# A change to a kernel

A Trainium2 kernel in raw Bass. Each change is traced through the code before it is run; then its result is given, and at the end why.

## The inputs

From the reference program:

~~~python
D_MODEL = 1024
BATCH = 1
SEQ = 512
DEPTH = 2
N_A_LAYERS = DEPTH // 2
N_B_LAYERS = DEPTH - N_A_LAYERS
MLSTM_HEADS = 8
MLSTM_QK_DIM = D_MODEL // 2 // MLSTM_HEADS
MLSTM_V_DIM = D_MODEL // MLSTM_HEADS
MLSTM_CHUNK = 64
MLSTM_SPLITS = [MLSTM_HEADS * MLSTM_QK_DIM, MLSTM_HEADS * MLSTM_QK_DIM, MLSTM_HEADS * MLSTM_V_DIM,
                MLSTM_HEADS * MLSTM_V_DIM, MLSTM_HEADS, MLSTM_HEADS]
MLSTM_IN = sum(MLSTM_SPLITS)
FOX_HEADS = 16
FOX_HEAD_DIM = D_MODEL // FOX_HEADS
FOX_BLOCK = 128
D_FF = 2816
CONV_WIDTH = 3
EPS = 1e-6
GRID_W = 64
CTX_LEN = 256
CHUNK = 128
A_GROUPS = 4
A_W = D_MODEL // 2
A_GROUP_DIM = A_W // A_GROUPS
B_HEAD_DIM = 64
B_W = D_MODEL // 2
B_HEADS = B_W // B_HEAD_DIM
WIN_H = 8
WIN_W = 16
MIX_IN = 2 * A_W + 3 * B_W
MIX_OUT = A_W + B_W
CONV_K = 31
CONV_W = D_MODEL
FFN = 4 * D_MODEL
N_EVEN = (DEPTH + 1) // 2
N_ODD = DEPTH // 2
NEG = -1e30
_drawn_inputs = setup_inputs
def setup_inputs(seed=0):
    out = dict(first_inputs(seed))
    for name, value in second_inputs(seed + 1).items():
        if name != "x":
            out[name + "_2"] = value
    return out
def setup_inputs(seed=0):
    import zlib
    import numpy as np
    out = dict(_drawn_inputs(seed))
    spreads = {}
    factors = {'ctx_2': 7.063,
     'c_ctx_2': 3.069,
     'norm_g_2': 3.366,
     'ln_v_g_2': 8.0,
     'b_sp_2': 7.914,
     'rpb_2': 64.0,
     'b_pw1_2': 35.934,
     'b_dw_2': 26.412,
     'ln_c_g_2': 41.724,
     'ln_c_b_2': 64.0,
     'b_pw2_2': 64.0}
    for name, (base, spread) in spreads.items():
        noise = np.random.default_rng([zlib.crc32(name.encode()), seed]).standard_normal(out[name].shape)
        drawn = base * np.exp(spread * noise) if base else spread * noise
        out[name] = __import__('jax').numpy.asarray(drawn.astype(out[name].dtype))
    for name, factor in factors.items():
        out[name] = (out[name] * factor).astype(out[name].dtype)
    return out
~~~

## The kernel

This version passes the check below. Parts that the changes do not touch are left out, as marked.

~~~python
from contextlib import ExitStack
import concourse.bass as bass
from concourse import mybir
ALU = mybir.AluOpType
ACT = mybir.ActivationFunctionType
AX = mybir.AxisListType
F32 = mybir.dt.float32
F32R = mybir.dt.float32r
P = 128
T = 512
TB = T // P
D = 1024
DT = D // P
CTX = 256
EPS = 1e-6
NEG = -1e30
FF1 = 2816
FF1_T = FF1 // P
FF2 = 4096
SLOTS = 4
KC = 4
# ... lines 22 to 27 stand in the diff
    ("norm_mix_pre", 16), ("norm_mix_post", 16), ("norm_ffn_pre", 16), ("norm_ffn_post", 16),
    ("mlstm_norm", 8), ("kv_norm", 8), ("ffn_conv_w", 264), ("ffn_conv_b", 88), ("norm_g_2", 32),
    ("ln_v_g_2", 4), ("b_pw1_2", 16), ("w_dw_2", 248), ("b_dw_2", 8), ("ln_c_g_2", 8), ("ln_c_b_2", 8),
    ("b_pw2_2", 8), ("final_g_2", 8), ("b_mod_2", 96), ("c_2", 8), ("c_ctx_2", 8), ("b_sp_2", 4),
]
ROW = {}
_n = 0
for _name, _rows in VECTORS:
    ROW[_name] = _n
    _n += _rows
VROWS = _n
VBLOCKS = -(-VROWS // P)
def vector_dmas():
    found = []
    for name, count in VECTORS:
        n = 0
        while n < count:
            r = ROW[name] + n
# ... lines 46 to 50 left out
def linear_plan():
# ... lines 52 to 68 left out
    plan, c, g = {}, 0, 0
    for name, n, k in stages:
        plan[name] = dict(name=name, groups=n, ktiles=k, chunk=c, group=g)
# ... lines 72 to 81 left out
HIDDEN = {"f0": 0, "f1": 22, "s0": 44, "s1": 60}
def build(nc, a, out, consts):
    plan, chunks = linear_plan()
    with ExitStack() as ctx:
        arena = ctx.enter_context(nc.sbuf_tensor("arena", [P, 212736 // 4], F32))
        origin = 16512
        def at(name, offset, shape, dt=F32):
            return nc.alloc_sbuf_tensor_at(name, shape, dt, offset=origin + offset)
        def sem(name):
            return ctx.enter_context(nc.semaphore(name))
        K = 1024
        X = at("X", 0, [P, DT, T])
        Y = at("Y", 16 * K, [P, DT, T])
        H_hi = at("H_hi", 32 * K, [P, DT, T], F32R)
        H_lo = at("H_lo", 48 * K, [P, DT, T], F32R)
# ... lines 97 to 104 left out
        VT = at("VT", 184 * K, [P, VBLOCKS * P])
        S = at("S", 188 * K, [P, 4, T])
        SQ = at("SQ", 196 * K, [P, 2, T])
# ... lines 108 to 116 left out
        ident = small("ident", [P, P])
# ... lines 118 to 152 left out
        xK = at("xK", 112 * K, [P, DT, T])
        xV = at("xV", 128 * K, [P, TB, D])
        xQ = at("xQ", 144 * K, [P, DT, T])
# ... lines 156 to 167 left out
        ct = at("ct", 24 * K, [P, DT, CTX])
# ... lines 169 to 171 left out
        cK = at("cK", 128 * K, [P, 4, CTX])
        cV = at("cV", 132 * K, [P, 2, 512])
        nQ = at("nQ", 136 * K, [P, 4, T])
        tbias = at("tbias", 144 * K, [P, 8, 14, 64])
        tb_head = at("tb_head", 172 * K, [P, 14 * 64])
        nPT1 = at("nPT1", 188 * K, [P, 6, T])
# ... lines 178 to 184 stand in the diff
        hi_done = sem("hi_done")
        lo_done = sem("lo_done")
        chunk_used = sem("chunk_used")
        freed_a = sem("freed_a")
        freed_d = sem("freed_d")
        h_ready = sem("h_ready")
# ... lines 191 to 225 left out
        hid_l = sem("hid_l")
        row_a = sem("row_a")
        row_d = sem("row_d")
        row_t = sem("row_t")
        row_c = sem("row_c")
        ml = {k: sem(f"ml_{k}") for k in ("stg", "dg", "bc", "n0", "n1", "s", "e", "p", "num", "sq", "ss", "st",
                                          "y", "nar")}
# ... lines 233 to 243 stand in the diff
            TOKENS += [(d["t"], 4), (d["m"], 4), (d["pt"], 2), (d["e"], 2), (d["o"], 2), (d["y"], 1)]
        done = sem("done")
        block = ctx.enter_context(nc.Block())
        vt = lambda name, t: VT[:, ROW[name] + t:ROW[name] + t + 1]
        by = {}
        read_a = read_d = 0
        for name, st in plan.items():
# ... lines 251 to 253 left out
            if name[0] == "f" and "up" in name or name in ("n_out", "p_1", "p_2"):
                kind = "D"
            st["by"] = kind
            st["freed"] = read_a if kind == "A" else read_d
            if kind == "A":
                read_a += st["groups"]
            else:
                read_d += st["groups"]
            st["totals"] = (read_a, read_d)
        order = list(plan)
        for prev, name in zip([None] + order, order):
            plan[name]["before"] = plan[prev]["totals"] if prev else (0, 0)
        used_after = lambda name: 4 + 2 * (plan[name]["group"] + plan[name]["groups"])
        ident4 = ident[:].unsqueeze(1).to_broadcast([P, TB, P])
        def h_ready_wait(eng, name, t):
            eng.wait_ge(h_ready, READY[name] + t + 1)
        def fill_act(act, name, ready, shift, after, n=T):
            if after:
                act.wait_ge(chunk_used, after)
            for t in range(DT):
                h_ready_wait(act, name, t)
                if shift:
                    ins = act.activation(H_hi[:, t, 0:n], S[:, t % 4, 0:n], ACT.Identity, bias=shift(t))
                else:
                    ins = act.activation(H_hi[:, t, 0:n], S[:, t % 4, 0:n], ACT.Copy)
                ins.then_inc(h_hi, 1)
        def fill_dve(dve, name, produce, shift, after, n=T):
            def low(t):
                dve.wait_ge(h_hi, FILL[name] + t + 1)
                if shift:
                    ins = dve.scalar_tensor_tensor(H_lo[:, t, 0:n], S[:, t % 4, 0:n], shift(t), H_hi[:, t, 0:n],
                                                   ALU.add, ALU.subtract)
                else:
                    ins = dve.tensor_tensor(H_lo[:, t, 0:n], S[:, t % 4, 0:n], H_hi[:, t, 0:n], ALU.subtract)
                ins.then_inc(h_lo, 1)
            if after:
                dve.wait_ge(chunk_used, after)
            for t in range(DT):
                if FILL[name] + t - 3 > 0:
                    dve.wait_ge(h_lo, FILL[name] + t - 3)
                produce(t, S[:, t % 4, 0:n]).then_inc(h_ready, 1)
# ... lines 295 to 297 left out
        def split_act(act, name, ready, src):
            for t in range(DT):
                ready(t)
                act.activation(H_hi[:, t, :], src[:, t, :], ACT.Copy).then_inc(h_hi, 1)
        def split_dve(dve, name, src):
            for t in range(DT):
                dve.wait_ge(h_hi, FILL[name] + t + 1)
                dve.tensor_tensor(H_lo[:, t, :], src[:, t, :], H_hi[:, t, :], ALU.subtract).then_inc(h_lo, 1)
# ... lines 306 to 317 left out
        def norm_dve(dve, name, blocks=TB):
# ... lines 319 to 324 left out
            dve.tensor_tensor(Dg[:, 0:blocks, :], ident[:].unsqueeze(1).to_broadcast([P, blocks, P]),
                              rs[:, 0:blocks].unsqueeze(2).to_broadcast([P, blocks, P]), ALU.mult).then_inc(n_dg, 1)
            dve.wait_ge(n_bc, i + 1)
            return M[:, 1, 0:blocks * P]
        def pre_dve(dve, name, src, gain, shift, after, blocks=TB):
# ... lines 330 to 333 left out
        def residual_dve(dve, name, gain):
            row = norm_dve(dve, name)
            b = RESIDS[name]
            def add(t):
                dve.wait_ge(r_t, b - 8 + t + 1)
                dve.tensor_tensor(X[:, t, :], X[:, t, :], S[:, t % 4, :], ALU.add).then_inc(x_ready, 1)
            for t in range(DT):
                if t >= 4:
                    dve.wait_ge(x_ready, b + t - 3)
                dve.scalar_tensor_tensor(S[:, t % 4, :], Y[:, t, :], gain(t), row, ALU.mult, ALU.mult).then_inc(r_t, 1)
                if t:
                    add(t - 1)
            add(7)
        def split_hi(act, chunk, i, j):
            act.wait_ge(raw_landed[j], i * 32 + 32 * (chunk // 4 + 1))
            act.wait_ge(chunk_used, i * 4 + (chunk + j + 1))
            act.activation(w_hi[:, j, :], raw[:, j, :], ACT.Copy).then_inc(hi_done, 1)
# ... lines 351 to 357 stand in the diff
                    if more:
                        split(eng, st["chunk"] + 4, i, 2 * p)
                        split(eng, st["chunk"] + 4, i, 2 * p + 1)
                    if evacuate:
                        eng.wait_ge(chunk_used, i * 4 + (2 * st["group"] + 2 * p + 6))
                        evacuate(i, p, i * 2 + p)
            n = st["groups"] // 2
# ... lines 365 to 370 stand in the diff
        def two(tile, g):
            return tile[:, ds(g * 2, 2), :]
        def gate_weights_act(act, n):
            act.wait_ge(g_dma, 32 if n == 0 else 48)
            act.activation(gw_hi[:], gw_raw[:], ACT.Copy).then_inc(g_hi, 1)
        def gate_weights_dve(dve, n):
            dve.wait_ge(g_hi, n + 1)
            dve.tensor_tensor(gw_lo[:], gw_raw[:], gw_hi[:], ALU.subtract).then_inc(g_lo, 1)
        def ffn1_act(act, layer):
            base = HIDDEN[f"f{layer}"]
            cw = ROW["ffn_conv_w"] + 132 * layer
            cb = ROW["ffn_conv_b"] + 44 * layer
            for part in range(3):
                def up(i, p, g):
                    u = g + (base + 8 * part)
                    act.wait_ge(hid_l, g + (base + 8 * part) + 1)
                    for h in range(2):
                        t = g + (8 * part + 22 * h)
                        act.activation(S[:, h, :], G[:, 2 * p + h, :], ACT.Identity, bias=VT[:, ds(t + cb, 1)],
                                       scale=VT[:, ds(t + (cw + 88), 1)]).then_inc(f_a, 1)
                    act.wait_ge(f_d, u * 3 + 2)
                    act.activation(S[:, 2, :], S[:, 0, :], ACT.Gelu_apprx_tanh).then_inc(f_g, 1)
                    act.wait_ge(f_m, u + 1)
                    act.activation(hid_hi[:, ds(g, 1), :], S[:, 3:4, :], ACT.Copy).then_inc(hid_h, 1)
                groups(act, f"f{layer}_up{part}", split_hi, up)
                def down(i, p, g):
                    act.activation(two(Y, g), G[:, 2 * p:2 * p + 2, :], ACT.Copy).then_inc(freed_a, 1)
                groups(act, f"f{layer}_down{part}", split_hi, down if part == 0 else None)
        def ffn1_dve(dve, layer):
            base = HIDDEN[f"f{layer}"]
            cw = ROW["ffn_conv_w"] + 132 * layer
            for part in range(3):
                freed = plan[f"f{layer}_up{part}"]["freed"]
                def up(i, p, g):
                    u = g + (base + 8 * part)
                    def tap(h, j):
                        w = VT[:, ds(g + (8 * part + 22 * h + cw + 44 * j), 1)]
                        k = 2 - j
                        return dve.scalar_tensor_tensor(S[:, h, k:T], G[:, 2 * p + h, 0:T - k], w, S[:, h, k:T],
                                                        ALU.mult, ALU.add)
                    dve.wait_ge(f_a, u * 2 + 1)
                    tap(0, 1).then_inc(f_d, 1)
                    dve.wait_ge(f_d, u * 3 + 1)
                    tap(0, 0).then_inc(f_d, 1)
                    dve.wait_ge(f_a, u * 2 + 2)
                    tap(1, 1).then_inc(f_d, 1)
                    dve.wait_ge(f_d, u * 3 + 3)
                    tap(1, 0).then_inc(freed_d, 1)
                    dve.wait_ge(freed_d, g + (2 + freed + 1))
                    dve.wait_ge(f_g, u + 1)
                    dve.tensor_tensor(S[:, 3, :], S[:, 1, :], S[:, 2, :], ALU.mult).then_inc(f_m, 1)
                    dve.wait_ge(hid_h, u + 1)
                    dve.tensor_tensor(hid_lo[:, ds(g, 1), :], S[:, 3:4, :], hid_hi[:, ds(g, 1), :],
                                      ALU.subtract).then_inc(hid_l, 1)
                groups(dve, f"f{layer}_up{part}", split_lo, up)
                def down(i, p, g):
                    y = two(Y, g)
                    dve.tensor_tensor(y, G[:, 2 * p:2 * p + 2, :], y, ALU.add).then_inc(freed_d, 1)
                if part:
                    dve.wait_ge(freed_a, 2 + plan[f"f{layer}_down0"]["totals"][0])
                    if part == 2:
                        dve.wait_ge(freed_d, 2 + plan[f"f{layer}_down1"]["totals"][1])
                groups(dve, f"f{layer}_down{part}", split_lo, down if part else None)
        w_mod, MCH = a["w_mod_2"], 256
        def pool_mod(pool):
            pool.wait_ge(cs_ready, 1)
            pool.tensor_tensor(cs[:], cs[:], VT[:, ROW["c_2"]:ROW["c_2"] + 16], ALU.mult).then_inc(pool_c, 1)
# ... lines 438 to 444 left out
            def run(layer, vec, count, acc):
                for half in range(2):
                    load(layer, half, 0, 0)
                def body(i, more):
                    def step(ins, k):
                        ins.then_inc(pool_c, 1)
                        pool.wait_ge(pool_c, i * 7 + (n[0] + k))
                    for half in range(2):
                        w = mod_w[:, half]
                        pool.wait_ge(mod_landed[half], i * 16 + 16 * (lands[0] + 1))
                        col = cs[:, 8 * vec + 4 * half:8 * vec + 4 * half + 4].unsqueeze(2).to_broadcast([P, 4, MCH])
                        step(pool.tensor_tensor(w, w, col, ALU.mult), 3 * half + 1)
                        step(pool.tensor_tensor(w[:, 0:2], w[:, 0:2], w[:, 2:4], ALU.add), 3 * half + 2)
                        dst = mod_t[:] if half == 0 else w[:, 0]
                        step(pool.tensor_tensor(dst, w[:, 0], w[:, 1], ALU.add), 3 * half + 3)
                        if more and half == 0:
                            load(layer, 0, MCH, i)
                    step(pool.tensor_tensor(acc[:, ds(i * MCH, MCH)], mod_t[:], mod_w[:, 1, 0], ALU.add), 7)
                    if more:
                        load(layer, 1, MCH, i)
# ... lines 465 to 472 left out
            pool.wait_ge(chunk_used, used_after("f1_up2"))
# ... lines 474 to 489 left out
        def mod_pe(pe, layer):
            pe.wait_ge(mod_done, layer + 1)
            for j in range(48):
                mm = pe.matmul(M[:, 3, j:j + 1], mod_acc[:, j * P:j * P + P], ones[:, 0:1], start=(j == 0),
                               stop=False, skip_group_check=True)
            for j in range(16 if layer == 0 else 0):
                mm = pe.matmul(M[:, 3, 48 + j:49 + j], ctx_acc[:, j * P:j * P + P], ones[:, 0:1], start=False,
# ... lines 497 to 511 left out
        HP = 64
        def mlstm_pe(pe, spread):
            pe.wait_ge(row_c, 2)
            for q, r in enumerate((5, 6, 10)):
                for b in range(TB):
                    mm = pe.transpose(M[:, 3, (q * TB + b) * 8:(q * TB + b) * 8 + 8], rows[0:8, r, b * P:b * P + P],
# ... lines 518 to 520 left out
            with pe.Fori(0, 4) as i:
                for e in range(2):
# ... lines 523 to 537 left out
                    for s in range(TB):
                        pe.wait_ge(ml["p"], h * 4 + (s + 5))
                        mm = pe.matmul(M[:, 2, s * P:T], Vp[:, 256 * s + P * e:256 * s + P * e + P],
# ... lines 541 to 548 left out
                    for b in range(TB):
                        mm = pe.matmul(M[:, 3, 4 + b:5 + b], SQ[:, 0, b * P:b * P + P], ones[:, 0:1], start=False,
# ... lines 551 to 554 left out
        def mlstm_act(act):
# ... lines 556 to 566 left out
            with act.Fori(0, 4) as i:
                for e in range(2):
# ... lines 569 to 574 left out
                    for s in range(TB):
                        act.wait_ge(ml["p"], h * 4 + (s + 3))
                        bias = gates_T[:, 0, s, ds(h, 1)]
                        one = act.activation(Lg[:, s % 2, 0:P], N1[:, s * P:s * P + P], ACT.Exp, bias=bias)
                        if s < 3:
                            one = act.activation(Lg[:, s % 2, P:T - s * P], N0[:, (s + 1) * P:T], ACT.Exp, bias=bias)
# ... lines 581 to 663 left out
        def soft_pe(pe, c):
            d, ctx_keys = c["d"], c is near
            def scores(h, e, b):
                hs = slice(HP * e, HP * e + HP)
                if ctx_keys:
# ... lines 669 to 671 left out
                    one = pe.matmul(G[:, q + 1, 0:CTX], c["Qp"][hs, b * P:b * P + P], c["Kp"][hs, T:T + CTX],
# ... lines 673 to 701 left out
            def body(i, first, last):
                if first:
                    pe.wait_ge(d["stg"], 1)
                    scores(0, 0, 0)
                for e in range(2):
                    h = i * 2 + e
                    for b in range(TB):
                        if b < 3:
                            scores(h, e, b + 1)
                        elif e == 0:
                            scores(h + 1, 1, 0)
                        elif not last:
                            pe.wait_ge(d["stg"], i + 2)
                            scores(h + 1, 0, 0)
                        if b == 2 and not ctx_keys and not (last and e == 1):
                            row(h + 1)
                        if b == 3:
                            turn(h, 0)
                        elif not (first and e == 0):
                            turn(h + (-1), b + 1)
                        if b == 3 and not (first and e == 0):
                            if e == 1:
                                pe.wait_ge(d["stv"], i + 1)
                            values(h + (-1), 1 - e)
# ... lines 726 to 758 left out
            def body(i, first, last):
                for e in range(2):
                    h = i * 2 + e
                    for b in range(TB):
                        exps(h, b)
                        if b == 3:
                            turned(h, e, 0)
                        elif not (first and e == 0):
                            turned(h + (-1), 1 - e, b + 1)
                        if b == 2 and not ctx_keys and not (last and e == 1):
                            row(h + 1, 1 - e)
# ... lines 770 to 775 left out
        def soft_dve(dve, link, c, keys_queries, values_in, out_tile, first_tile):
            d, ctx_keys = c["d"], c is near
            lg = c["Lg"]
            def logits(h, e, b):
# ... lines 780 to 789 left out
                else:
# ... lines 791 to 796 left out
                    one = dve.tensor_tensor_reduce(lg[:, b, n:n + P], G[:, b, n:n + P], c["N1"][:, e, n:n + P], -1.0,
# ... lines 798 to 820 left out
            def body(i, first, last):
                for e in range(2):
                    h = i * 2 + e
                    for b in range(TB):
                        logits(h, e, b)
                        if b >= 2:
                            scaled(h, b - 2)
                        elif not (first and e == 0):
                            scaled(h + (-1), b + 2)
                        if not (last and e == 1):
                            if b == 1 and not ctx_keys:
                                diagonal(h + 1)
                            if b == 3 and not ctx_keys:
                                masked(h + 1, 1 - e)
                            if b == 3 and ctx_keys:
                                biases(h + 1)
                        if b == 3 and e == 1 and not last:
                            dve.wait_ge(d["s"], i * 8 + 8)
                            keys_queries(i + 1).then_inc(d["stg"], 1)
                        if b == 3 and not (first and e == 0):
                            output(h + (-1), 1 - e, i if e else i + (-1))
                        if b == 3 and e == 0:
                            dve.wait_ge(d["o"], i * 2 + 2)
                            values_in(i).then_inc(d["stv"], 1)
# ... lines 845 to 863 left out
        def fox_pe(pe):
            pe.wait_ge(row_c, 4)
            for b in range(TB):
                mm = pe.transpose(M[:, 3, b * 16:b * 16 + 16], rows[0:16, 4, b * P:b * P + P], ident[0:16, 0:16])
# ... lines 868 to 928 left out
        def bias_pe(pe):
# ... lines 930 to 934 left out
            with pe.Fori(0, 2) as i:
                for q in range(2):
                    pe.wait_ge(sel_dma[q], i * 16 + 16)
                    for r in range(4):
                        pe.wait_ge(tb_e, i * 8 + (4 * q + r + 1))
                        for k in range(4):
                            mm = pe.matmul(G[:, r, k * 112:k * 112 + 112],
# ... lines 942 to 967 left out
        def even_pe(pe, spread):
            pe.wait_ge(wsp_dma, 16)
            for g in range(4):
                mm = pe.transpose(M[:, 2, g * P:g * P + P], S[:, 0, g * P:g * P + P], ident[:])
# ... lines 972 to 976 left out
            for g in range(4):
                for b in range(TB):
                    mm = pe.matmul(G[:, g, b * P:b * P + P], g_tm[:, b, g * P:g * P + P],
# ... lines 980 to 983 left out
        def even_act(act):
# ... lines 985 to 990 left out
            act.activation(bn[:, :, 1:2], bn[:, :, 1:2], ACT.Sqrt, bias=eps[:, 0:1]).then_inc(sg_r, 1)
            soft_act(act, near)
            split_act(act, "mix", lambda t: act.wait_ge(na["y"], 9), Y)
        def even_dve(dve, link):
# ... lines 995 to 997 left out
            dve.wait_ge(freed_a, 2 + plan["n_v"]["totals"][0])
            dve.wait_ge(chunk_used, used_after("n_v"))
            st = att[:, 7936:8032].rearrange("p (j k) -> p j k", k=6)
            for j in range(16):
                one = dve.bn_stats(st[:, j, :], g_tm[:, j // 4, (j % 4) * P:(j % 4) * P + P])
            link(one)
            for j in range(16):
                one = dve.bn_aggr(bn[:, j, :], st[:, j, :])
            one.then_inc(sg_v, 1)
            dve.wait_ge(sg_r, 1)
            link(dve.reciprocal(bn[:, :, 1:2], bn[:, :, 1:2]))
            for j in range(16):
                v = g_tm[:, j // 4, (j % 4) * P:(j % 4) * P + P]
                one = dve.tensor_scalar(v, v, bn[:, j, 0:1], bn[:, j, 1:2], ALU.subtract, ALU.mult)
            one.then_inc(sg_n, 1)
            dve.wait_ge(sg_b, 1)
            for g in range(4):
                dve.wait_ge(sg_m, g + 1)
# ... lines 1016 to 1020 left out
            dve.wait_ge(tb_e, 20)
            def keys_queries(i):
                for dst, src in ((Kt[:, 0:T], nK), (Kt[:, T:T + CTX], cK), (near["Qp"], nQ)):
                    one = dve.tensor_copy(dst, src[:, ds(i, 1), :].rearrange("p a n -> p (a n)"))
# ... lines 1025 to 1036 left out
        def add_to_x(dve, name, first):
            dve.wait_ge(freed_d, 2 + plan[name]["before"][1])
            def evacuate(i, p, g):
                for m in range(2):
                    x = X[:, ds(g * 2 + m, 1), :]
                    one = dve.scalar_tensor_tensor(x, G[:, 2 * p + m:2 * p + m + 1, :], mod[:, ds(g * 2 + (m + first), 1)],
                                                   x, ALU.mult, ALU.add)
                one.then_inc(freed_d, 1)
            groups(dve, name, split_lo, evacuate)
        def ffn2_act(act, layer):
            for part in range(4):
                base = HIDDEN[f"s{layer}"] + 4 * part
                def up(i, p, g):
                    act.wait_ge(hid_l, g + (base + 1))
                    act.activation(S[:, 0:2, :], G[:, 2 * p:2 * p + 2, :], ACT.Relu).then_inc(freed_a, 1)
                    act.wait_ge(f_m, g + (base + 1))
                    act.activation(two(hid_hi, g), S[:, 2:4, :], ACT.Copy).then_inc(hid_h, 1)
                groups(act, f"s{layer}_up{part}", split_hi, up)
                groups(act, f"s{layer}_down{part}", split_hi, None)
        def ffn2_dve(dve, layer):
            for part in range(4):
                base = HIDDEN[f"s{layer}"] + 4 * part
                freed = plan[f"s{layer}_up{part}"]["freed"]
                def up(i, p, g):
                    dve.wait_ge(freed_a, g + (2 + freed + 1))
                    dve.tensor_tensor(S[:, 2:4, :], S[:, 0:2, :], S[:, 0:2, :], ALU.mult).then_inc(f_m, 1)
                    dve.wait_ge(hid_h, g + (base + 1))
                    dve.tensor_tensor(two(hid_lo, g), S[:, 2:4, :], two(hid_hi, g), ALU.subtract).then_inc(hid_l, 1)
                groups(dve, f"s{layer}_up{part}", split_lo, up)
                add_to_x(dve, f"s{layer}_down{part}", 40)
        def second_pe(pe, linear, norm, from_h, spread):
            bias_pe(pe)
            pe.wait_ge(ctx_dma, 16)
            for t in range(DT):
# ... lines 1071 to 1074 left out
                for b in range(2):
                    mm = pe.transpose(M[:, 2 + t % 2, b * P:b * P + P], ctx_tm[:, b, t * P:t * P + P], ident[:])
                mm.then_inc(ct_t, 1)
            norm("ctx", 2)
            pe.wait_ge(tb_e, 20)
            linear("c_k", H_hi, H_lo, need=from_h("ctx"), n=CTX)
            linear("c_v", H_hi, H_lo, "T", need=from_h("ctx"), n=CTX)
            norm("even")
            for name, mode in (("n_u", "F"), ("n_g", "T"), ("n_q", "F"), ("n_k", "F"), ("n_v", "T")):
                linear(name, H_hi, H_lo, mode, need=from_h("even"))
            even_pe(pe, spread)
            linear("n_out", H_hi, H_lo, need=from_h("mix"))
            def ffn2(layer):
                for part in range(4):
                    base = HIDDEN[f"s{layer}"] + 4 * part
                    linear(f"s{layer}_up{part}", H_hi, H_lo, need=from_h(f"mlp{layer}"))
                    linear(f"s{layer}_down{part}", hid_hi, hid_lo,
                           need=lambda t, base=base: pe.wait_ge(hid_l, base + t // 2 + 2))
            norm("mlp0")
# ... lines 1094 to 1102 stand in the diff
            mm.then_inc(cv_s, 1)
            spread(cv_dg, 1, cv_bc)
            norm("conf")
            linear("p_2", H_hi, H_lo, need=from_h("conf"))
            norm("mlp1")
            ffn2(1)
            norm("final")
            for t in range(DT):
                pe.wait_ge(fin_t, t + 1)
                if t >= 4:
                    pe.wait_ge(fin_c, t - 3)
                for b in range(TB):
                    mm = pe.transpose(G[:, t % 4, b * P:b * P + P], S[:, t % 4, b * P:b * P + P], ident[:])
                mm.then_inc(fin_m, 1)
        def after_x(eng, name):
            st = plan[name]
            return lambda t: eng.wait_ge(freed_d, 2 + st["freed"] + t // 2 + 1)
        def second_act(act):
# ... lines 1121 to 1123 left out
            fill_act(act, "ctx", None, lambda t: cmod[:, t:t + 1], used_after("f1_up2"), CTX)
            act.wait_ge(tb_mm, 6)
            plain(act, "c_k", lambda g: two(cK, g), lambda p: G[:, 2 * p:2 * p + 2, 0:CTX])
            plain(act, "c_v", lambda g: cV[:, :, ds(g * GC, GC)],
                  lambda p: G[:, 2 * p, :].rearrange("p (b n) -> p b n", b=2))
# ... lines 1129 to 1145 left out
            def glu(i, p, g):
                act.wait_ge(freed_d, g + (plan["p_1"]["freed"] + 1))
                act.activation(S[:, p, :], G[:, 2 * p + 1, :], ACT.Sigmoid,
                               bias=VT[:, ds(g + (ROW["b_pw1_2"] + 8), 1)]).then_inc(glu_a, 1)
            groups(act, "p_1", split_hi, glu)
            norm_act(act, "conf", Y, lambda t: act.wait_ge(cv_m, t + 1))
            for t in range(DT):
                act.wait_ge(cv_t, t + 1)
                act.activation(Y[:, t, :], S[:, t % 4, :], ACT.Silu, bias=vt("ln_c_b_2", t)).then_inc(cv_y, 1)
# ... lines 1155 to 1162 left out
            for t in range(DT):
                act.wait_ge(fin_m, t + 1)
                act.activation(x_tm[:, :, t * P:t * P + P], G[:, t % 4, :].rearrange("p (b n) -> p b n", b=4),
                               ACT.Copy).then_inc(fin_c, 1)
        def split_one(act, t):
            act.wait_ge(cv_y, t + 1)
            act.activation(H_hi[:, t, :], Y[:, t, :], ACT.Copy).then_inc(h_hi, 1)
        def plain(act, name, dst, src=None, func=ACT.Copy, scale=1.0):
            def evacuate(i, p, g):
                s = src(p) if src else G[:, 2 * p:2 * p + 2, :]
                act.activation(dst(g), s, func, scale=scale).then_inc(freed_a, 1)
            groups(act, name, split_hi, evacuate)
        def second_dve(dve, link):
            for t in range(DT):
# ... lines 1177 to 1180 left out
            pre_dve(dve, "ctx", ct, lambda t: cgain[:, t:t + 1], lambda t: cmod[:, t:t + 1], used_after("f1_up2"), 2)
            for name in ("c_k", "c_v"):
                groups(dve, name, split_lo, None)
            pre_dve(dve, "even", X, lambda t: gain1[:, t:t + 1], lambda t: mod[:, t:t + 1], used_after("c_v"))
            for name in ("n_u", "n_g", "n_q", "n_k", "n_v"):
                groups(dve, name, split_lo, None)
            even_dve(dve, link)
            add_to_x(dve, "n_out", 16)
            pre_dve(dve, "mlp0", X, lambda t: gain2[:, t:t + 1], lambda t: mod[:, 24 + t:25 + t],
                    used_after("n_out"))
            ffn2_dve(dve, 0)
            dve.wait_ge(freed_d, 2 + plan["s0_down3"]["totals"][1])
            mod_dve(dve, link, 1)
            dve.wait_ge(chunk_used, used_after("s0_down3"))
# ... lines 1195 to 1219 stand in the diff
            dve.tensor_tensor(Dg[:], ident4, rs[:].unsqueeze(2).to_broadcast([P, TB, P]), ALU.mult).then_inc(cv_dg, 1)
            dve.wait_ge(cv_bc, 1)
            for t in range(DT):
                dve.tensor_tensor(Y[:, t, :], Y[:, t, :], M[:, 1, :], ALU.subtract).then_inc(cv_m, 1)
            for t in range(DT):
                one = dve.tensor_scalar(X[:, t, :], X[:, t, :], gb[:, t:t + 1], None, ALU.add)
            link(one)
            row = norm_dve(dve, "conf")
            def low(t):
                dve.wait_ge(h_hi, FILL["conf"] + t + 1)
                dve.tensor_tensor(H_lo[:, t, :], Y[:, t, :], H_hi[:, t, :], ALU.subtract).then_inc(h_lo, 1)
            for t in range(DT):
                if t >= 4:
                    dve.wait_ge(cv_y, t - 3)
                dve.scalar_tensor_tensor(S[:, t % 4, :], Y[:, t, :], vt("ln_c_g_2", t), row, ALU.mult,
                                         ALU.mult).then_inc(cv_t, 1)
# ... lines 1236 to 1240 left out
            pre_dve(dve, "mlp1", X, lambda t: gain2[:, t:t + 1], lambda t: mod[:, 24 + t:25 + t], used_after("p_2"))
            ffn2_dve(dve, 1)
            row = norm_dve(dve, "final")
            for t in range(DT):
                if t >= 4:
                    dve.wait_ge(fin_m, t - 3)
                dve.scalar_tensor_tensor(S[:, t % 4, :], X[:, t, :], vt("final_g_2", t), row, ALU.mult,
                                         ALU.mult).then_inc(fin_t, 1)
        @block.sync
        def _(sp):
            sp.dma_start(x_tm[:], a["x"].rearrange("b (t p) d -> p (b t) d", p=P)).then_inc(x_dma, 16)
            sp.dma_start(ident[:], consts["ident"]).then_inc(c_dma, 16)
# ... lines 1253 to 1265 left out
            def load_stage(name, source):
                st = plan[name]
                with sp.Fori(0, st["groups"] // 2) as i:
                    for p in range(2):
                        src = source(i * 2 + p)
                        for j in range(2):
                            c = 2 * p + j
                            k1 = min(KC, st["ktiles"] - KC * j)
                            sp.wait_ge(lo_done, i * 4 + (st["chunk"] + c + 1))
# ... lines 1275 to 1308 left out
            ffn1(1)
            second_loads(sp, load_stage, cols, pairs)
        @block.gpsimd
        def _(pool):
            pool.memset(v_rows[:], 0.0).then_inc(setup_p, 1)
            pool.memset(ones[:], 1.0).then_inc(chunk_used, 4)
            pool.memset(eps[:], EPS).then_inc(lo_done, 4)
# ... lines 1316 to 1329 stand in the diff
                            c = 2 * p + j
                            pe.wait_ge(lo_done, i * 4 + (st["chunk"] + c + 5))
                            nk = min(KC, st["ktiles"] - KC * j)
                            wh = w_hi[:, c, :].rearrange("p (k n) -> p k n", k=KC)
                            wl = w_lo[:, c, :].rearrange("p (k n) -> p k n", k=KC)
                            if mode == "F":
                                for m in range(2):
                                    for k in range(nk):
                                        t = KC * j + k
                                        if p == 0 and m == 0:
                                            need(t)
                                        ms = slice(m * P, m * P + P)
                                        for q, (lw, rh) in enumerate(((wh, hi), (wh, lo), (wl, hi))):
                                            mm = pe.matmul(G[:, 2 * p + m, 0:n], lw[:, k, ms], rh[:, t, 0:n],
                                                           start=(t == 0 and q == 0),
                                                           stop=(t == st["ktiles"] - 1 and q == 2),
                                                           skip_group_check=True)
                            else:
                                for b in range(n // P):
                                    bs = slice(b * P, b * P + P)
                                    for k in range(nk):
                                        t = KC * j + k
                                        if p == 0 and b == 0:
                                            need(t)
                                        for q, (lh, rw) in enumerate(((hi, wh), (lo, wh), (hi, wl))):
                                            mm = pe.matmul(G[:, 2 * p + b // 2, (b % 2) * GC:(b % 2) * GC + GC],
                                                           lh[:, t, bs], rw[:, k, :],
                                                           start=(t == 0 and q == 0 and b % 2 == 0),
# ... lines 1358 to 1363 stand in the diff
                i = NORM[name]
                for t in range(DT):
                    pe.wait_ge(n_sq, 8 * i + t + 1)
                    if t == 0 and i:
                        pe.wait_ge(n_sd, i)
                    for b in range(blocks):
                        mm = pe.matmul(M[:, 0, b:b + 1], SQ[:, t % 2, b * P:b * P + P], ones[:, 0:1],
                                       start=(t == 0 and b == 0), stop=(t == 7), skip_group_check=True)
                    mm.then_inc(n_ss, 1)
# ... lines 1373 to 1377 left out
            def gate_rows(first, fill):
                pe.wait_ge(g_lo, first + 1)
                for t in range(DT):
                    pe.wait_ge(h_lo, FILL[fill] + t + 1)
                    for q, (lw, rh) in enumerate(((gw_hi, H_hi), (gw_hi, H_lo), (gw_lo, H_hi))):
                        mm = pe.matmul(M[:, 2, :], lw[:, t, :], rh[:, t, :], start=(t == 0 and q == 0),
                                       stop=(t == 7 and q == 2))
                mm.then_inc(g_mm, 1)
            pe.wait_ge(c_dma, 80)
            pe.wait_ge(chunk_used, 4)
            pe.wait_ge(v_dma, 16 * VECTOR_DMAS)
            for r in range(VBLOCKS):
                mm = pe.transpose(G[:, r // 4, (r % 4) * P:(r % 4) * P + P], v_rows[:, r, :], ident[:])
            mm.then_inc(setup_t, 1)
            pe.wait_ge(x_dma, 16)
            for t in range(DT):
                if t >= 2:
                    pe.wait_ge(x_ready, t - 1)
                for b in range(TB):
                    mm = pe.transpose(M[:, 2 + t % 2, b * P:b * P + P], x_tm[:, b, t * P:t * P + P], ident[:])
                mm.then_inc(setup_t, 1)
# ... lines 1399 to 1408 left out
            def ffn1(layer):
                base = HIDDEN[f"f{layer}"]
                for part in range(3):
                    linear(f"f{layer}_up{part}", H_hi, H_lo, need=from_h(f"ffn{layer}"))
                    linear(f"f{layer}_down{part}", hid_hi, hid_lo,
                           need=lambda t, part=part: pe.wait_ge(hid_l, base + 8 * part + t + 2))
# ... lines 1415 to 1434 left out
        def _(act):
# ... lines 1436 to 1441 left out
            act.activation(cs[:], VT[:, ROW["c_2"]:ROW["c_2"] + 16], ACT.Sigmoid).then_inc(cs_ready, 1)
# ... lines 1443 to 1455 left out
            def y_ready(name):
                st = plan[name]
# ... lines 1458 to 1488 left out
        def _(dve):
# ... lines 1490 to 1514 left out
            pre_dve(dve, "kv", X, lambda t: vt("kv_norm", t), None, used_after("f0_up2"))
            gate_weights_dve(dve, 1)
            groups(dve, "kv_k", split_lo, None)
            groups(dve, "kv_v", split_lo, None)
            pre_dve(dve, "pre1", X, lambda t: vt("norm_mix_pre", 8 + t), None, used_after("kv_v"))
            groups(dve, "x_q", split_lo, None)
            groups(dve, "x_g", split_lo, None)
            fox_dve(dve, link)
            groups(dve, "x_out", split_lo, None)
            residual_dve(dve, "post1", lambda t: vt("norm_mix_post", 8 + t))
            pre_dve(dve, "ffn1", X, lambda t: vt("norm_ffn_pre", 8 + t), None, used_after("x_out"))
# ... lines 1526 to 1528 left out
class Chain:
    def __init__(self, engine, semaphore):
        self.engine, self.semaphore, self.n, self.i, self.per, self.k = engine, semaphore, 0, None, 0, 0
    def __call__(self, ins):
        ins.then_inc(self.semaphore, 1)
        if self.i is None:
            self.n += 1
            self.engine.wait_ge(self.semaphore, self.n)
# ... lines 1537 to 1542 stand in the diff
        assert self.k == self.per, (self.k, self.per)
        self.n += self.per * times
        self.i = None
_NAMES = ["x"] + [n for n, _ in VECTORS] + [
    "mlstm_w_in", "mlstm_b_gate", "mlstm_w_out", "kv_w", "kv_b_f", "fox_w_qg", "fox_w_out", "ffn_w_up",
    "ffn_w_down", "ctx_2", "w_mod_2", "w_in_2", "w_out_2", "w_sp_2", "rpb_2", "w_pw1_2", "w_pw2_2", "w_ff1_2",
    "w_ff2_2"]
def shape_constants():
# ... lines 1551 to 1560 left out
    return {"ident": np.eye(P, dtype=np.float32), "mask": mask, "mask_t": np.ascontiguousarray(mask.T),
# ... lines 1562 to 1579 left out
~~~

## The check

Each version is built for the chip and then run in the instruction-level simulator with its race detector on. The run must end, and the outputs must be finite and agree with the reference within bounds. A version can fail by a data race, a semaphore race, a deadlock, NaN or inf, wrong values, a read of memory that it has not written, or a refusal by the build. The simulator fills memory that was never written with NaN and refuses most reads of bytes that still belong to an earlier tile.

## Change 1, to the kernel above

~~~diff
--- before.py
+++ after.py
@@ -22,6 +22,8 @@
 GC = 256
 CONV_K = 31
 PAD = CONV_K // 2
+PE_TAPS = 12
+V_TAPS = CONV_K - PE_TAPS
 def ds(a, n):
     return bass.ds(a, n)
 VECTORS = [
@@ -178,7 +180,8 @@
         sel = at("sel", 32 * K, [64, 2, 16 * P])
         rp = at("rp", 48 * K, [120, 64])
         rm = at("rm", 49 * K, [64, 8, 14])
-        yp = at("yp", 112 * K, [P, DT, T + 2 * PAD])
+        yp = at("yp", 112 * K, [P, 2, T + 2 * PAD])
+        tap_diag = at("tap_diag", 117 * K, [P, 2, PE_TAPS, P])
         G = ctx.enter_context(nc.psum_tensor("G", [P, 4, 512], F32))
         M = ctx.enter_context(nc.psum_tensor("M", [P, 4, 512], F32))
         raw_landed = [sem(f"raw_landed{i}") for i in range(SLOTS)]
@@ -233,11 +236,11 @@
         fx = {k: sem(f"fx_{k}") for k in ("stg", "dg", "bc", "n0", "s", "m", "e", "p", "t", "pt", "o", "y", "stv")}
         na = {k: sem(f"na_{k}") for k in ("stg", "stv", "s", "m", "e", "p", "t", "pt", "o", "y")}
         (rp_dma, tb_t, tb_r, tb_b, tb_mm, tb_e, ctx_dma, ct_t, ct_c, wsp_dma, sg_t, sg_w, sg_dg, sg_bc, sg_b, sg_v,
-         sg_r, sg_n, sg_m, glu_a, cv_d, cv_s, cv_r, cv_dg, cv_bc, cv_m, cv_t, cv_y, fin_t, fin_m, fin_c) = [
+         sg_r, sg_n, sg_m, glu_a, cv_d, cv_s, cv_r, cv_dg, cv_bc, cv_m, cv_t, cv_y, cv_w, cv_pe, cv_v, fin_t, fin_m, fin_c) = [
             sem(k) for k in ("rp_dma tb_t tb_r tb_b tb_mm tb_e ctx_dma ct_t ct_c wsp_dma sg_t sg_w sg_dg sg_bc sg_b "
-                             "sg_v sg_r sg_n sg_m glu_a cv_d cv_s cv_r cv_dg cv_bc cv_m cv_t cv_y fin_t fin_m "
+                             "sg_v sg_r sg_n sg_m glu_a cv_d cv_s cv_r cv_dg cv_bc cv_m cv_t cv_y cv_w cv_pe cv_v fin_t fin_m "
                              "fin_c").split()]
-        TOKENS = [(freed_a, 2), (freed_d, 2), (hid_l, 1), (tb_mm, 2), (tb_e, 4), (ml["p"], 4)]
+        TOKENS = [(freed_a, 2), (freed_d, 2), (hid_l, 1), (tb_mm, 2), (tb_e, 4), (cv_pe, 2), (cv_d, 2), (ml["p"], 4)]
         TOKENS += [(ml[k], 1) for k in ("n0", "n1", "bc", "y", "sq", "st", "ss", "num", "e")]
         TOKENS += [(fx[k], 1) for k in ("n0", "bc")]
         for d in (fx, na):
@@ -351,7 +354,7 @@
         def split_lo(dve, chunk, i, j):
             dve.wait_ge(hi_done, i * 4 + (chunk + j + 1))
             dve.tensor_tensor(w_lo[:, j, :], raw[:, j, :], w_hi[:, j, :], ALU.subtract).then_inc(lo_done, 1)
-        def groups(eng, name, split, evacuate):
+        def groups(eng, name, split, evacuate, peel=False):
             st = plan[name]
             def body(i, more):
                 for p in range(2):
@@ -365,6 +368,10 @@
             if name == order[-1]:
                 for i in range(n):
                     body(i, i < n - 1)
+            elif peel:
+                body(0, True)
+                with eng.Fori(0, n - 1) as i:
+                    body(i + 1, True)
             else:
                 with eng.Fori(0, n) as i:
                     body(i, True)
@@ -1094,9 +1101,17 @@
             ffn2(0)
             mod_pe(pe, 1)
             norm("odd")
-            linear("p_1", H_hi, H_lo, need=from_h("odd"))
-            for t in range(DT):
-                pe.wait_ge(cv_d, t + 1)
+            def taps(g, p):
+                pe.wait_ge(cv_w, g + 1)
+                pe.wait_ge(freed_d, g + (2 + plan["p_1"]["freed"] + 1))
+                pe.wait_ge(cv_d, g + 1)
+                for j in range(PE_TAPS):
+                    mm = pe.matmul(M[:, 2 + p, :], tap_diag[:, p, j, :], yp[:, p, V_TAPS + j:V_TAPS + j + T],
+                                   start=(j == 0), stop=(j == PE_TAPS - 1))
+                mm.then_inc(cv_pe, 1)
+            linear("p_1", H_hi, H_lo, need=from_h("odd"), behind=taps)
+            for t in range(DT):
+                pe.wait_ge(cv_d, t + 3)
                 for b in range(TB):
                     mm = pe.matmul(M[:, 0, b:b + 1], Y[:, t, b * P:b * P + P], ones[:, 0:1],
                                    start=(t == 0 and b == 0), stop=(t == 7), skip_group_check=True)
@@ -1195,25 +1210,37 @@
             link(dve.memset(yp[:], 0.0))
             pre_dve(dve, "odd", X, lambda t: gain1[:, t:t + 1], lambda t: mod[:, t:t + 1], used_after("s0_up3"))
             dve.wait_ge(n_bc, NORM["odd"] + 1)
+            def total(g, p):
+                dve.wait_ge(cv_pe, g + 3)
+                y = Y[:, ds(g, 1), :]
+                dve.tensor_tensor(y, y, M[:, 2 + p:3 + p, :], ALU.add).then_inc(cv_d, 1)
             def glu(i, p, g):
-                if p == 0:
-                    link.enter(i, 2 * (CONV_K - 1))
+                looped = not isinstance(i, int)
+                if p == 0 and looped:
+                    link.enter(i + (-1), 2 * V_TAPS)
                 dve.wait_ge(glu_a, g + 1)
-                dve.scalar_tensor_tensor(yp[:, ds(g, 1), PAD:PAD + T], G[:, 2 * p:2 * p + 1, :],
+                dve.wait_ge(cv_pe, g + 1)
+                dve.scalar_tensor_tensor(yp[:, p:p + 1, PAD:PAD + T], G[:, 2 * p:2 * p + 1, :],
                                          VT[:, ds(g + ROW["b_pw1_2"], 1)], S[:, p:p + 1, :], ALU.add,
                                          ALU.mult).then_inc(freed_d, 1)
                 dve.wait_ge(freed_d, g + (2 + plan["p_1"]["freed"] + 1))
-                y = Y[:, ds(g, 1), :]
+                y, other = Y[:, ds(g, 1), :], S[:, 2:3, :]
                 tap = lambda j: VT[:, ds(g + (ROW["w_dw_2"] + 8 * j), 1)]
-                link(dve.tensor_scalar(y, yp[:, ds(g, 1), 0:T], tap(0), VT[:, ds(g + ROW["b_dw_2"], 1)], ALU.mult,
-                                       ALU.add))
-                for j in range(1, CONV_K):
-                    one = dve.scalar_tensor_tensor(y, yp[:, ds(g, 1), j:j + T], tap(j), y, ALU.mult, ALU.add)
-                    if j < CONV_K - 1:
-                        link(one)
-                one.then_inc(cv_d, 1)
-            groups(dve, "p_1", split_lo, glu)
-            link.leave(4)
+                link.post(dve.tensor_scalar(y, yp[:, p:p + 1, 0:T], tap(0), VT[:, ds(g + ROW["b_dw_2"], 1)],
+                                            ALU.mult, ALU.add))
+                link.post(dve.tensor_scalar(other, yp[:, p:p + 1, 1:1 + T], tap(1), None, ALU.mult))
+                for j in range(2, V_TAPS):
+                    acc = other if j % 2 else y
+                    link.wait(1)
+                    link.post(dve.scalar_tensor_tensor(acc, yp[:, p:p + 1, j:j + T], tap(j), acc, ALU.mult, ALU.add))
+                link.wait(0)
+                if looped or p:
+                    total(g + (-1), 1 - p)
+                dve.tensor_tensor(y, y, other, ALU.add).then_inc(cv_v, 1)
+                dve.wait_ge(cv_v, g + 1)
+            groups(dve, "p_1", split_lo, glu, peel=True)
+            link.leave(DT // 2 - 1)
+            total(DT - 1, 1)
             dve.wait_ge(cv_s, 1)
             dve.tensor_scalar(rs[:], M[:, 0, 0:4], 1.0 / D, None, ALU.mult).then_inc(cv_r, 1)
             dve.wait_ge(cv_r, 1)
@@ -1316,14 +1343,22 @@
             pool.wait_ge(setup_t, 9)
             pool.memset(gw_raw[:], 0.0).then_inc(setup_p, 1)
             pool_mod(pool)
+            pool.wait_ge(chunk_used, used_after("s0_down3"))
+            taps = VT[:, ROW["w_dw_2"]:ROW["w_dw_2"] + 8 * CONV_K].rearrange("p (j t) -> p j t", t=8)
+            with pool.Fori(0, DT // 2) as i:
+                for p in range(2):
+                    pool.wait_ge(cv_pe, i * 2 + (p + 1))
+                    pool.tensor_tensor(tap_diag[:, p], ident[:].unsqueeze(1).to_broadcast([P, PE_TAPS, P]),
+                                       taps[:, V_TAPS:CONV_K, ds(i * 2 + p, 1)].to_broadcast([P, PE_TAPS, P]),
+                                       ALU.mult).then_inc(cv_w, 1)
         @block.tensor
         def _(pe):
-            def linear(name, hi, lo, mode="F", need=None, n=T):
+            def linear(name, hi, lo, mode="F", need=None, n=T, behind=None):
                 st = plan[name]
                 sem_, base = (freed_a, st["freed"]) if st["by"] == "A" else (freed_d, st["freed"])
                 pe.wait_ge(freed_a, 2 + st["before"][0])
                 pe.wait_ge(freed_d, 2 + st["before"][1])
-                with pe.Fori(0, st["groups"] // 2) as i:
+                def body(i, first):
                     for p in range(2):
                         pe.wait_ge(sem_, i * 2 + (base + p + 1))
                         for j in range(2):
@@ -1358,6 +1393,16 @@
                                                            stop=(t == st["ktiles"] - 1 and q == 2 and b % 2 == 1),
                                                            skip_group_check=True)
                             mm.then_inc(chunk_used, 1)
+                        if behind and not (first and p == 0):
+                            behind(i * 2 + (p - 1), 1 - p)
+                if behind:
+                    body(0, True)
+                    with pe.Fori(0, st["groups"] // 2 - 1) as i:
+                        body(i + 1, False)
+                    behind(st["groups"] - 1, 1)
+                else:
+                    with pe.Fori(0, st["groups"] // 2) as i:
+                        body(i, True)
             def from_h(fill):
                 return lambda t: pe.wait_ge(h_lo, FILL[fill] + t + 1)
             def norm(name, blocks=TB):
@@ -1537,6 +1582,15 @@
         else:
             self.k += 1
             self.engine.wait_ge(self.semaphore, self.i * self.per + (self.n + self.k))
+    def post(self, ins):
+        ins.then_inc(self.semaphore, 1)
+        if self.i is None:
+            self.n += 1
+        else:
+            self.k += 1
+    def wait(self, behind):
+        base = self.n + (0 if self.i is None else self.k) - behind
+        self.engine.wait_ge(self.semaphore, base if self.i is None else self.i * self.per + base)
     def enter(self, i, per):
         self.i, self.per, self.k = i, per, 0
     def leave(self, times):
~~~

### Trace

1. The hunks, in order.
- Constants PE_TAPS = 12, V_TAPS = 19.
- `yp` shrinks to two slots; `tap_diag` is added at 117 K.
- New semaphores are `cv_w`, `cv_pe`, `cv_v`; `cv_pe` and `cv_d` get 2 tokens each.
- `groups` gains `peel`: body 0 in Python, then a loop of n - 1.
- PE gains `taps`, writing banks M[2] and M[3]; its column sums now wait for `cv_d` at t + 3.
- DVE `glu` keeps taps 0 to 18 in two accumulators, Y and S[:, 2]; `total` adds the PE part.
- Pool builds `tap_diag` from `ident` and VT.
- `linear` gains `behind`, with a peeled first pair.
- `Chain` gains `post` and `wait`.

2. Space. One `yp` slot is 542 * 4 = 2168 bytes, two are 4336, so `yp` runs from 114688 to 119024. `tap_diag` starts at 117 * 1024 = 119808 and takes 2 * 12 * 128 * 4 = 12288 bytes, ending at 132096. The old `yp` ended at 114688 + 17344 = 132032. The new use is 64 bytes longer, up to exactly 129 K. The tiles in the omitted allocation lines are not printed, and nothing printed that is live in this phase begins in those 64 bytes: `xV` and `cK` start at 128 K but belong to earlier phases. No overlap is shown.

3. Could Pool write `tap_diag` while a previous owner is in use? It first waits `pool.wait_ge(chunk_used, used_after("s0_down3"))`, the same threshold DVE takes before the `yp` memset. PE reached it after waiting on `hid_l`, which follows ACT's and DVE's hidden writes. The memset now covers only the two `yp` slots, so it does not touch `tap_diag`. All 12 * 128 columns of each `tap_diag` slot are written by the Pool product before PE reads them.

4. Pool operands are all SBUF, so the ban on PSUM for GpSimd does not arise. `taps[:, 19:31, ds(g, 1)]` is [P, 12, 1], broadcast to [P, 12, 128]. The VT column is ROW + 8 * j + t, which matches `tap(j)` = g + ROW + 8 * j. The diagonal matmul gives yp times tap per channel. The last PE slice ends at 19 + 11 + 512 = 542, in bounds. Operands are plain F32, and the 512-column output fills exactly one bank.

5. PE trips. Body(0, True): p = 0 makes no call; p = 1 calls behind(0, 0). Loop i = 0 passes 1: p = 0 calls behind(1, 1), p = 1 calls behind(2, 0). Loop i = 2 passes 3: behind(5, 1), behind(6, 0). Then behind(7, 1). All eight groups occur once, with slot g % 2. Other `linear` calls take the old loop with `behind` None.

6. Can a tap matmul overwrite M[2 + p] before `total` has read it? taps(g) waits `cv_d` >= g + 1. For g = 0, 1 the two tokens serve. For g = 2 it needs 3, that is tokens plus total(0); for g = 7 it needs 8, total(5). The earlier use of bank 3 is the mod sums, read in `mod_dve` ahead of `glu` on DVE; taps(1) also waits for `freed_d` of group 1. Different banks serve the adjacent groups, so DVE reads one while PE writes the other. No collision follows.

7. `yp` and `tap_diag` reuse. `glu` waits `cv_pe` >= g + 1 before writing slot p: at g = 2 it needs 3, taps(0) complete. DVE's own reads of that slot ended with `link.wait(0)` and the `cv_v` wait. PE reads `yp` only after `freed_d` g + 2 + freed + 1, the increment on that very write. Pool waits `i * 2 + (p + 1)` = g + 1 on `cv_pe`, so slot 0 is rebuilt after taps(0), slot 1 at g = 7 after taps(5). `cv_w` >= g + 1 orders the build before PE. The padding columns are zeroed once in both slots and never rewritten.

8. Does the delayed `total` deadlock? glu(1) runs total(0), waiting `cv_pe` >= 3. PE issues taps(0) after group 1's matmuls; those need low chunks split before or in DVE body 0 or earlier, G banks freed before, nothing from glu(1)'s end. taps(0) needs `freed_d` of group 0 and `cv_w` 1, both met. For a middle trip, glu(4) waits taps(3), which needs group 4 matmuls, freed 3, total(1) and Pool build 3; build 3 needs taps(1). All come earlier. At the end total(7) waits 10 = 2 + 8, met by the trailing behind(7, 1). The cycle stays open.

9. Chain counts. Per group: 2 starting posts plus j = 2..18, 17 posts, makes 19. Two groups make 38 = 2 * V_TAPS, so the assertion in `leave` holds. The peeled body adds 38 to `n` directly; the loop enters with `i + (-1)`, the raw counter 0, 1, 2, and `leave(3)` adds 114. Right totals.

10. Is `link.wait(1)` enough for a read-after-write? Before j = 2, two posts stand and the wait covers the first, which wrote Y. Before j = 3, three posts stand and the wait covers the second, which wrote S[:, 2]. Before j = 18 the wait covers post 17, j = 16, the last Y writer. `wait(0)` covers both before the sum. The Trainium skill says the Vector queue is strict FIFO, and that a same-engine read-after-write needs a semaphore; it has one here. `residual_dve` already waits one increment behind an outstanding one, on `r_t`.

11. Y and S[:, 2]. The final sum is waited by `cv_v` >= g + 1, eight increments with no token, before total(g) in the next group reads Y[g]. S[:, 2] last held fill tile 6 of "odd"; ACT's and DVE's reads of it precede `h_lo`, which precedes the first group's `chunk_used`. ACT's sigmoid uses S[:, 0] and S[:, 1] only. PE's sums wait `cv_d` t + 3, total(t), with t = 7 needing 10.

12. Peel and thresholds. `groups` body 0 uses plain integers, then i + 1 in `i * 4 + ...`; the products match the old loop, and ACT's unpeeled loop issues the same `hi_done` and `chunk_used` sequence. `freed_d` still gains one per group. The semaphore total cannot be formed from printed lines, but three more is small.

13. Weighing: no fault emerges. The riskiest access is PE's write of M[:, 2 + p] beside DVE's delayed read, closed by `pe.wait_ge(cv_d, g + 1)` against the two tokens. Arithmetic covers all 31 taps and the bias once. The residual doubt lies in omitted allocations and token setup. The forecast is a pass.

Verdict before the run: it passes the check (chance of passing: 86 in 100).

### Result

The version passed the check.

## Why change 1 passed

A near version deadlocked:

~~~text
DeadlockException: Deadlock detected!
simulate(): machine quiescent with 17 timeline(s) still parked — deadlock:
  core 0 I-14648: parked on SemWait { wait: SyncWait { sync_type: semaphore, id: 102, ant_name: Some("raw_landed2"), wait_mode: sem_ge_reg, wait_value: None, wait_reg: Some("Activation_tmp_14619") }, receive_overhead_ns: 4 }
  core 0 I-19369: parked on SemWait { wait: SyncWait { sync_type: semaphore, id: 131, ant_name: Some("chain_d"), wait_mode: sem_ge_imm, wait_value: Some(295), wait_reg: None }, receive_overhead_ns: 7 }
[cut]
~~~

From that version to this one:

~~~diff
--- before.py
+++ after.py
@@ -1590,5 +1590,5 @@
             self.k += 1
     def wait(self, behind):
-        base = self.n + self.k - behind
+        base = self.n + (0 if self.i is None else self.k) - behind
         self.engine.wait_ge(self.semaphore, base if self.i is None else self.i * self.per + base)
     def enter(self, i, per):
~~~

The weak spot is the Chain bookkeeping in the peeled first body. `leave` adds `self.per * times` to `self.n` and sets `self.i = None`, but the printed lines show no reset of `self.k`; only `enter` zeroes it. In the peel, `looped` is false, so `enter` is skipped, and `post` raises only `self.n`. A count left over from an earlier chained loop would therefore still sit in `self.k`.

The code's rule is that a straight-line wait of DVE on its own `chain_d` may ask only for increments already issued. The line that keeps it is `base = self.n + (0 if self.i is None else self.k) - behind`, which leaves the old count out.

The near version computed `self.n + self.k - behind` there. Its DVE wait on `chain_d` is parked with mode `sem_ge_imm` and value 295, which fits an unlooped wait set too high by the stale count. That this is the first wait in the peel is likely, since the message names no source line and the earlier `enter` calls are left out. The Activation wait on `raw_landed2` is likely a consequence: with DVE stopped, `lo_done` no longer advances and the weight loads behind it stop.

Inside the loop the count is valid: two groups of 19 posts give 38, equal to `2 * V_TAPS`, and `leave(DT // 2 - 1)` adds 3 * 38 = 114.

The trace in hindsight. The forecast rested mainly on steps 6 to 10. Step 9 counts 38 per pair and 114 for the loop correctly, and step 10 places the waits correctly, but neither asks what `self.k` holds while `self.i` is None. The near version's fault lay exactly there, so the riskiest line was passed over. Step 13 instead named PE's write of M[:, 2 + p] beside DVE's delayed read, which `pe.wait_ge(cv_d, g + 1)` does close. Step 2 rested on left-out allocations and step 6 on the left-out body of `mod_dve`; the run settles both doubts for the simulator only. A chip run of this version is not run.

To carry over. When a loop body is peeled into straight-line code, check every counter that a helper keeps between loops, and confirm that a count kept within a loop body, such as `self.k`, is reset after the last loop or ignored by the unlooped branch.
